# A change to a kernel

A Trainium2 kernel in raw Bass. Each change is traced through the code before it is run; then its result is given, and at the end why.

## The inputs

From the reference program:

~~~python
D_MODEL = 1024
BATCH = 1
SEQ = 1024
DEPTH = 1
CONV_WIDTH = D_MODEL // 2
CONV_K = 3
N_HEADS = 4
HEAD_DIM = D_MODEL // 16
V_DIM = 2 * HEAD_DIM
ATTN_WIDTH = N_HEADS * V_DIM
N_BRANCH = 2
D_FF = 4 * D_MODEL
Q_BLOCK = 128
EPS = 1e-6
IN_WIDTH = 3 * CONV_WIDTH + 3 * ATTN_WIDTH + N_BRANCH * D_MODEL
kernel_name = "hybrid_shortconv_diffattn_alibi_encoder"
_drawn_inputs = setup_inputs
def setup_inputs(seed: int = 0) -> dict:
    key = jax.random.key(seed)
    ks = jax.random.split(key, 12)
    f32 = jnp.float32
    n = lambda k, shp: jax.random.normal(k, shp, dtype=f32)
    return {
        "x": n(ks[0], (BATCH, SEQ, D_MODEL)),
        "w_in": n(ks[1], (DEPTH, D_MODEL, IN_WIDTH)) * D_MODEL ** -0.5,
        "b_gate": 0.01 * n(ks[2], (DEPTH, N_BRANCH, D_MODEL)),
        "conv_w": n(ks[3], (DEPTH, CONV_K, CONV_WIDTH)) * CONV_K ** -0.5,
        "w_conv_out": n(ks[4], (DEPTH, CONV_WIDTH, D_MODEL)) * CONV_WIDTH ** -0.5,
        "lambda_qk": 0.1 * n(ks[5], (DEPTH, 4, HEAD_DIM)),
        "subln_g": 1.0 + 0.02 * n(ks[6], (DEPTH, V_DIM)),
        "w_attn_out": n(ks[7], (DEPTH, ATTN_WIDTH, D_MODEL)) * ATTN_WIDTH ** -0.5,
        "w_o": n(ks[8], (DEPTH, D_MODEL, D_MODEL)) * D_MODEL ** -0.5,
        "norm_g": 1.0 + 0.02 * n(ks[9], (DEPTH, 4, D_MODEL)),
        "w_ff1": n(ks[10], (DEPTH, D_MODEL, D_FF)) * D_MODEL ** -0.5,
        "w_ff2": n(ks[11], (DEPTH, D_FF, D_MODEL)) * D_FF ** -0.5,
    }
def setup_inputs(seed=0):
    import zlib
    import numpy as np
    out = dict(_drawn_inputs(seed))
    spreads = {}
    factors = {'b_gate': 8.0, 'subln_g': 5.575}
    for name, (base, spread) in spreads.items():
        noise = np.random.default_rng([zlib.crc32(name.encode()), seed]).standard_normal(out[name].shape)
        drawn = base * np.exp(spread * noise) if base else spread * noise
        out[name] = __import__('jax').numpy.asarray(drawn.astype(out[name].dtype))
    for name, factor in factors.items():
        out[name] = (out[name] * factor).astype(out[name].dtype)
    return out
~~~

## The kernel

This version passes the check below. Parts that the changes do not touch are left out, as marked.

~~~python
from contextlib import ExitStack
import concourse.bass as bass
from concourse import mybir
ALU = mybir.AluOpType
ACT = mybir.ActivationFunctionType
F32 = mybir.dt.float32
F32R = mybir.dt.float32r
P = 128
D = 1024
S = 1024
KT = D // P
TT = S // P
HALF = 512
NH = S // HALF
CONV_K = 3
CT = D // 2 // P
HEADS = 4
HD = D // 16
QB = S // P
FF = 4 * D
FP = FF // P
FFC = 4
EPS = 1e-6
LAM_INIT = 0.8 - 0.6
SCALE = HD ** -0.5
SLOPES = [2.0 ** (-8.0 * (h + 1) / HEADS) for h in range(HEADS)]
RING = 2
PAR_G = 0
PAR_B = PAR_G + 4 * KT
PAR_C = PAR_B + 2 * KT
PAR_S = PAR_C + CONV_K * CT
NPAR = PAR_S + 1
COL_H, COL_B, COL_C = 0, CT * P, 2 * CT * P
COL_Q = 3 * CT * P
COL_K = COL_Q + HEADS * P
COL_V = COL_K + HEADS * P
# ... lines 37 to 43 stand in the diff
FIRST_TURN = [x for x in TURN if x not in FROM_LAST_HEAD]
AFTER = [steps("C7 g0 O0 g1 T7 TL7 ZS0 g2 AV1 ZS1 g3 O1 ZS2"), steps("ZS3 OS0 g0 OS1 g1 OS2 g2 OS3 g3")]
PANELS = ["q", "k", "v", "h", "c", "b", "g"]
GATE_PANELS = 2
HEAD_PANELS = len(PANELS) - 1 + GATE_PANELS
HEAD_UNITS = 2 * HEAD_PANELS
GATE_TURNS = 2 * KT // GATE_PANELS
TB = {x: n for n, x in enumerate([x for x in FIRST_TURN if x[0] in ("VT", "T", "AV", "O")]
                                 + [x for x in FROM_LAST_HEAD if x[0] in ("T", "AV", "O")])}
TB_USES = len(TB)
# ... lines 54 to 61 left out
PAIR0, PAIRS = FFC // 2, FP // 2
NPAIR = PAIRS - PAIR0
KH = KT // 2
MIX_ORDER = []
for _p in range(PAIR0, PAIRS - 1):
    MIX_ORDER += [("X1", _p)] + [("X4", _p - 1)] * (_p > PAIR0) + [("Y", _p)] + [("Z2", _p - 1)] * (_p > PAIR0)
    MIX_ORDER += [("X2", _p), ("Z1", _p), ("X3", _p)]
MIX_ORDER += [("X1", PAIRS - 1), ("X4", PAIRS - 2), ("Z2", PAIRS - 2), ("X2", PAIRS - 1), ("Y", PAIRS - 1),
              ("X3", PAIRS - 1), ("Z1", PAIRS - 1), ("X4", PAIRS - 1), ("Z2", PAIRS - 1)]
MIX_AT = {x: n + 1 for n, x in enumerate(MIX_ORDER)}
KEPT = ("F11", "S3", "S2", "F22", "S1", "F12", "S4")
STEPS = PAIRS
Y_STEPS = len(KEPT) * STEPS
X_BANK, Z_BANK = (6, 7, 2, 3), (4, 5, 0, 1)
SLOTS = 4
HT = TT // NH
# ... lines 78 to 84 stand in the diff
def unit_of(i, kind, n, after=False):
    if after:
        return i * (2 * GATE_PANELS) + (2 * HEADS * (len(PANELS) - 1) + n)
    return i * HEAD_UNITS + (2 * PANELS.index(kind) + n)
def panel_of(i, kind, n, after=False, ahead=0):
    per, first = (GATE_PANELS, HEADS * (len(PANELS) - 1)) if after else (HEAD_PANELS, PANELS.index(kind))
    j = first + n // 2 + ahead
    return i * per + j, j % RING, i * (per // RING) + j // RING
def tb_use(i, kind, n):
    return (i - ((kind, n) in FROM_LAST_HEAD)) * TB_USES + TB[kind, n]
def one(ap, i):
    return ap[:, bass.ds(i, 1)].rearrange("p o c -> p (o c)")
def build(nc, x, w_in, b_gate, conv_w, w_conv_out, lambda_qk, subln_g, w_attn_out, w_o, norm_g,
# ... lines 98 to 101 left out
    def sem(name):
        return ctx.enter_context(nc.semaphore(name))
    with ctx:
        with ExitStack() as s0:
            act_hl = [sb("act_hi", [P, KT, S], F32R, s0), sb("act_lo", [P, KT, S], F32R, s0)]
        v12, v22 = sb("v12", [P, STEPS, HALF]), sb("v22", [P, STEPS, HALF])
        with ExitStack() as s0:
            w_raw = [sb(f"w_raw{s}", [P, KT, P], scope=s0) for s in range(RING)]
        f_raw = sb("f_raw", [P, SLOTS, HALF])
# ... lines 111 to 115 left out
        par = sb("par", [P, NPAR + 2])
# ... lines 117 to 124 left out
        neg_lam = par[:, NPAR:NPAR + 1]
        sub_gain = par[:, NPAR + 1:NPAR + 2]
        neg_max, exp_sum, recip = small[:, 0:2], small[:, 2:4], small[:, 4:6]
        weight2, eps, spare, maxima = small[:, 6:7], small[:, 7:8], small[:, 8:9], small[:, 10:12]
        dots, dot_exp, lam_diff = small[:, 12:14], small[:, 14:16], small[:, 16:17]
        with ExitStack() as scope:
            z = sb("z", [P, CT, S], scope=scope)
            o = sb("o", [P, HEADS, S], scope=scope)
            with ExitStack() as loop_scope:
                table = sb("alibi", [P, 2 * S - P], scope=loop_scope)
                inner = sb("inner", [P, S + 2], scope=loop_scope)
                with ExitStack() as s1:
                    xn = sb("xn", [P, TT, D], scope=s1)
                    xsq = [sb(f"xsq{s}", [P, D], scope=s1) for s in range(2)]
                    par_rows = sb("par_rows", [NPAR, P], scope=s1)
# ... lines 140 to 185 left out
        with ExitStack() as s7:
            v11, v21 = sb("v11", [P, STEPS, HALF], scope=s7), sb("v21", [P, STEPS, HALF], scope=s7)
            op = [sb(f"op{s}", [P, 4, HALF], F32R, s7) for s in range(SLOTS)]
# ... lines 189 to 191 left out
        hb = v12[:].rearrange("p (t n) c -> p t (n c)", n=NH)
# ... lines 193 to 195 left out
        f_rows = nc.dram_tensor("f_scratch", [len(KEPT), PAIRS, P, HALF], F32, kind="Internal").ap()
# ... lines 197 to 200 left out
        setup = sem("setup")
        vec_setup = sem("vector_setup")
        par_t = sem("par_transposed")
        par_ready = sem("par_ready")
        dots_ready = sem("lambda_dots_ready")
        dot_exp_ready = sem("lambda_exp_ready")
# ... lines 207 to 216 left out
        proj_done = sem("proj_done")
# ... lines 218 to 220 left out
        h_ready = sem("h_ready")
# ... lines 222 to 233 left out
        table_ready = sem("alibi_scaled")
# ... lines 235 to 260 left out
        f_sums, f_kept = sem("f_block_sums"), {n: sem(f"{n}_stored") for n in KEPT}
        t_steps, t_hi, t_split = sem("t_sum_steps"), sem("t_hi"), sem("t_split")
        pair_landed = [sem(f"pair_landed{s}") for s in range(2)]
        s_ready = sem("s_sums_ready")
        w11_hi, w11_split = sem("w11_w12_hi"), sem("w11_w12_split")
        s1_hi, s1_split = sem("s1_w22_hi"), sem("s1_w22_split")
        s2_hi, s2_split = sem("s2_s4_hi"), sem("s2_s4_split")
        s3_hi, s3_split = sem("s3_hi"), sem("s3_split")
        mix_done = sem("mix_done")
        x1_read, x2_read, x3_read, x4_read = (sem(f"x{n}_read") for n in (1, 2, 3, 4))
# ... lines 271 to 277 stand in the diff
        v_hi, v_split, f_hi, f_split = sem("v_hi"), sem("v_split"), sem("f_hi"), sem("f_split")
        step_done, y_done = sem("step_done"), sem("y_tile_done")
        c1_read, c22_read, c2_read = sem("c1_read"), sem("z1_read"), sem("c2_read")
        c21_sum, c22_sum, c11_sum = sem("c21_sum"), sem("c22_sum"), sem("c11_sum")
        sum_ya_ready, bias_y_ready = sem("sum_ya_ready"), sem("bias_y_ready")
        g3_landed = sem("last_gain_landed")
        sum_y_ready, dev_y_ready, inv_y_ready = sem("sum_y_ready"), sem("y_deviation_ready"), sem("y_inverse_ready")
        y_scaled, y_ready = sem("y_scaled"), sem("y_ready")
        h_landed = sem("h_landed")
        stored = sem("stored")
# ... lines 288 to 308 left out
        def panel_read(j):
            return max(FF1_ORDER.index((j, h)) for h in range(NH)) + 1
# ... lines 311 to 319 left out
        def f_block(name, p):
            name = {"S1": "F21", "S2": "F11"}.get(name, name)
            if name in ("S3", "S4"):
                return staging[1] if name == "S3" else s4_out[:]
            if p == 0:
                j, h = {"F11": (0, 0), "F12": (0, 1), "F21": (1, 0), "F22": (1, 1)}[name]
                return row(w_raw1[j])[:, half_cols[h]]
            k = ("F11", "F22", "F12", "F21").index(name)
# ... lines 328 to 330 left out
        def f_made(eng, name, p):
            if name in F_SUMS:
                eng.wait_ge(f_sums, 4 * p + F_SUMS.index(name) + 1)
            elif p < PAIR0:
                j, h = {"F11": (0, 0), "F12": (1, 0), "F21": (0, 1), "F22": (1, 1)}[name]
                eng.wait_ge(f_ready, FF1_ORDER.index((2 * p + j, h)) + 1)
            else:
                eng.wait_ge({"F11": f11_ready, "F12": f21_ready, "F21": f12_ready, "F22": f22_ready}[name], p - PAIR0 + 1)
        v_block = (v11, v12, v12, v12, v11, v21, v22)
        block = ctx.enter_context(nc.Block())
        @block.sync
        def _(sp):
# ... lines 343 to 403 left out
            def keep(name, p):
                f_made(sp, name, p)
                sp.dma_start(f_rows[KEPT.index(name), p], f_block(name, p)).then_inc(f_kept[name], 16)
# ... lines 407 to 409 left out
            keep("F11", 0)
            keep("F12", 0)
            sp.wait_ge(w_split, P_FF + FFC)
            pair_load(PAIR0)
            for name in ("F22", "S3", "S1", "S2", "S4"):
                keep(name, 0)
            keep("F11", 1)
            for name in ("F11", "F12", "F22", "S1", "S2"):
# ... lines 418 to 420 left out
            for name in ("S3", "F22", "S1", "S2", "F12", "S4"):
                keep(name, 1)
            def f_load(n):
                m, kt = divmod(n, STEPS)
                if n >= SLOTS:
                    sp.wait_ge(f_split, n - SLOTS + 1)
                    sp.wait_ge(f_kept[KEPT[m]], 16 * PAIRS)
                else:
                    sp.wait_ge(f_kept["F11"], 16 * (PAIRS - 2))
                sp.dma_start(f_raw[:, n % SLOTS], f_rows[m, kt]).then_inc(fr_landed[n % SLOTS], 16)
            v_rows = w2_t.rearrange("p (k n) c -> p k n c", n=2)
            def v_load(block, odd, h, first, count, semaphore):
                sp.dma_start(block[:, first:first + count], v_rows[:, first:first + count, odd, half_cols[h]]
                             ).then_inc(semaphore, 16)
            for p in range(PAIR0, PAIRS):
                if p > PAIR0:
                    keep("F22", p - 1)
                    keep("S3", p - 1)
                if p == PAIRS - 1:
                    for name in ("S1", "S2", "F12", "S4"):
                        keep(name, p - 1)
                    sp.wait_ge(mix_done, MIX_AT["X2", p])
                    for n in range(2):
                        v_load(v11, 0, 0, 4 * n, 4, v11_landed[n])
                keep("F11", p)
                if PAIR0 < p < PAIRS - 1:
                    for name in ("S1", "S2", "F12", "S4"):
                        keep(name, p - 1)
# ... lines 449 to 452 left out
                if p + 3 <= PAIRS:
                    sp.wait_ge(s2_split, p - PAIR0 + 2)
                    sp.wait_ge(s3_split, p - PAIR0 + 2)
                    if p + 3 < PAIRS:
                        pair_load(p + 3)
                    else:
                        for n in range(SLOTS):
                            f_load(n)
            p = PAIRS - 1
            sp.wait_ge(mix_done, MIX_AT["Z1", p])
            for n in range(2, 4):
# ... lines 464 to 490 stand in the diff
                    sp.wait_ge(h_stored, 16 * TT)
                    for t in range(TT):
                        h_load(t)
                elif n in FINISH_AT:
                    store(Y_ROWS[FINISH_AT.index(n)])
            for t in Y_ROWS[HT:]:
                store(t)
            sp.wait_ge(stored, 16 * TT)
        @block.gpsimd
        def _(pool):
            nc.gpsimd.memset(ident[:], 1.0).then_inc(setup, 1)
            pool.wait_ge(setup, 1)
            nc.gpsimd.affine_select(out=ident[:], in_=ident[:], compare_op=ALU.is_equal, fill=0.0, base=0,
                                    pattern=[[-1, P]], channel_multiplier=1).then_inc(setup, 1)
            nc.gpsimd.memset(ones[:], 1.0).then_inc(setup, 1)
            nc.gpsimd.iota(table[:], [[-1, 2 * S - P]], base=S - P, channel_multiplier=1,
                           allow_small_or_imprecise_dtypes=True).then_inc(setup, 1)
            nc.gpsimd.memset(inner[:], 0.0).then_inc(setup, 1)
# ... lines 509 to 511 left out
            for p in range(PAIRS):
                f_made(pool, "F11", p)
                f_made(pool, "F21", p)
                wait(pool, f_kept["S3"], 16 * p)
                f_sum("S3", p, "S3", "F11", "F21", ALU.subtract)
                f_made(pool, "F22", p)
                pool.wait_ge(f_sums, 4 * p + 1)
                f_sum("S1", p, "S1", "F21", "F22", ALU.add)
                pool.wait_ge(f_sums, 4 * p + 2)
                pool.wait_ge(f_kept["F11"], 16 * (p + 1))
                f_sum("S2", p, "S2", "S1", "F11", ALU.subtract)
                f_made(pool, "F12", p)
                pool.wait_ge(f_sums, 4 * p + 3)
                wait(pool, f_kept["S4"], 16 * p)
                f_sum("S4", p, "S4", "F12", "S2", ALU.subtract)
        @block.tensor
        def _(pe):
# ... lines 529 to 538 left out
            pe.wait_ge(setup, 3)
            nc.tensor.transpose(psum[:, 7, 0:NPAR], par_rows[:], ident[0:NPAR, 0:NPAR]).then_inc(par_t, 1)
# ... lines 541 to 549 left out
            def walk(i, steps, after=False):
                for kind, n in steps:
# ... lines 552 to 610 left out
            walk(0, FIRST_TURN[:1])
            turn_x(1)
            walk(0, FIRST_TURN[1:])
            with pe.Fori(1, HEADS) as i:
                walk(i, TURN)
            walk(HEADS, AFTER[0], True)
            walk(HEADS + 1, AFTER[1], True)
# ... lines 618 to 620 left out
            with pe.Fori(HEADS + len(AFTER), GATE_TURNS) as i:
                walk(i, [("g", n) for n in range(GATE_UNITS)], True)
# ... lines 623 to 689 left out
            def mix(bank, stat, moving, first, last):
                terms = [(kt, a, b) for kt in range(KH) for a, b in PASSES]
                for n, (kt, a, b) in enumerate(terms):
                    mm = nc.tensor.matmul(bank, stat(a, kt), moving(b)[:, kt], start=(first and n == 0),
                                          stop=(last and n == len(terms) - 1), skip_group_check=True)
                mm.then_inc(mix_done, 1)
            for kind, p in MIX_ORDER:
                i, s = p - PAIR0, p % 2
                x_bank, y_bank, z_bank = psum[:, s], psum[:, 2 + s], psum[:, 4 + s]
                if kind == "X1":
                    pe.wait_ge(w11_split, i + 1)
                    if i < 2:
                        pe.wait_ge(relu_done, FF_RING.index(s) + 1)
# ... lines 703 to 705 left out
                elif kind == "Y":
                    if i < 2:
                        pe.wait_ge(relu_done, FF_RING.index(2 + s) + 1)
# ... lines 709 to 711 left out
                elif kind == "X2":
# ... lines 713 to 717 left out
                elif kind == "Z1":
                    pe.wait_ge(s3_split, i + 1)
                    if i < 2:
                        pe.wait_ge(relu_done, FF_RING.index(4 + s) + 1)
# ... lines 722 to 746 left out
            def y_step(m, kt, t):
                n = m * STEPS + kt
                for a, b in PASSES:
                    mm = nc.tensor.matmul(psum[:, (X_BANK, Z_BANK)[m % 2][t]], op[n % SLOTS][:, 2 + a, token_cols(t)],
                                          op[n % SLOTS][:, b], start=(m in (0, 1, 5) and kt == 0 and (a, b) == PASSES[0]),
                                          stop=(m in (3, 5, 6) and kt == STEPS - 1 and (a, b) == PASSES[-1]),
# ... lines 753 to 757 left out
            for m in range(len(KEPT)):
                last = m == len(KEPT) - 1
                for kt in range(STEPS - SLOTS if last else STEPS):
                    operands(m * STEPS + kt)
# ... lines 762 to 766 left out
                if last:
                    for t in range(HT):
                        for kt in range(STEPS - SLOTS, STEPS):
                            if t == 0:
                                operands(m * STEPS + kt)
# ... lines 772 to 774 left out
        def _(act):
            for src, a, b in ((norm_g, PAR_G, PAR_B), (b_gate, PAR_B, PAR_C), (conv_w, PAR_C, PAR_S)):
                act.dma_start(par_rows[a:b, :], src.rearrange("l n (k c) -> (l n k) c", c=P)).then_inc(par_landed, 16)
            act.dma_start(par_rows[PAR_S:NPAR, :], subln_g).then_inc(par_landed, 16)
# ... lines 779 to 794 left out
            def u_hi_parts(h):
                for kt in range(KT):
                    n = h * KT + kt
                    act.wait_ge(xt_done, n + 1)
                    nc.scalar.activation(act_hl[0][:, kt, half_cols[h]], psum[:, SB + n % 4], ACT.Copy,
                                         scale=par[:, PAR_G + kt:PAR_G + kt + 1]).then_inc(u_hi, 1)
            row_sum(0)
            row_sum(2)
            act.wait_ge(vec_setup, 1)
# ... lines 804 to 806 left out
            act.wait_ge(par_ready, 1)
# ... lines 808 to 814 left out
            nc.scalar.activation(dot_exp, dots, ACT.Exp).then_inc(dot_exp_ready, 1)
            def walk(i, steps, after=False):
                for kind, n in steps:
# ... lines 818 to 847 left out
                    elif kind in "XM":
                        c = "MX".index(kind)
                        act.wait_ge(max_ready, i * (2 * QB) + (2 * n + 2 - c))
                        nc.scalar.activation(e[c][:], e[c][:], ACT.Exp, scale=SCALE, bias=neg_max[:, c:c + 1],
# ... lines 852 to 859 left out
                        nc.scalar.activation(dev[:], psum[:, TBK], ACT.Square).then_inc(osq_ready, 1)
                    elif kind == "O":
                        act.wait_ge(tb_done, tb_use(i, kind, n) + 1)
                        nc.scalar.activation(dev[:], psum[:, TBK], ACT.Sqrt, bias=eps, scale=1.0 / (2 * HD)
                                             ).then_inc(tb_free, 1)
                    elif kind == "ZS":
                        act.wait_ge(z_ready, NH * HEADS)
                        act.wait_ge(s_read, QB * HEADS)
                        nc.scalar.activation(z_hl[0][:, n], z[:, n], ACT.Copy).then_inc(zhi_ready, 1)
                    elif kind == "OS":
                        act.wait_ge(tb_free, HEADS * TB_USES)
                        act.wait_ge(o_scaled, 2 * n + 2)
                        nc.scalar.activation(o_hl[0][:, n], o[:, n], ACT.Copy).then_inc(ohi_ready, 1)
            walk(0, FIRST_TURN)
            with act.Fori(1, HEADS) as i:
                walk(i, TURN)
            for n, steps in enumerate(AFTER):
                walk(HEADS + n, steps, True)
            nc.scalar.preload_act_table(ACT.Tanh)
            with act.Fori(HEADS + len(AFTER), GATE_TURNS) as i:
                walk(i, [("g", n) for n in range(GATE_UNITS)], True)
            nc.scalar.preload_act_table(ACT.Sqrt)
            with act.Fori(0, KT // RING - 1) as i:
                for j in range(RING):
                    act.wait_ge(br_done, i * (4 * RING) + (4 * j + 4))
# ... lines 885 to 927 left out
            def hidden(n):
                act.wait_ge(ff1_done, n + 1)
                j, h = FF1_ORDER[n]
                slot = f_block({(0, 0): "F11", (1, 0): "F12", (0, 1): "F21", (1, 1): "F22"}[j % 2, h], j // 2)
# ... lines 932 to 969 left out
            def x1_copy(p):
                i = p - PAIR0
                act.wait_ge(mix_done, MIX_AT["X1", p])
                wait(act, f11_sum, i)
                nc.scalar.activation(x1_sum[:], psum[:, p % 2], ACT.Copy).then_inc(x1_read, 1)
            def x2_copy(p):
                i = p - PAIR0
                act.wait_ge(mix_done, MIX_AT["X2", p])
                wait(act, f21_sum, i)
                nc.scalar.activation(x2_sum[:], psum[:, p % 2], ACT.Copy).then_inc(x2_read, 1)
            def x3_copy(p):
                i = p - PAIR0
                act.wait_ge(mix_done, MIX_AT["X3", p])
                wait(act, f22_sum, i)
                nc.scalar.activation(x3_sum[:], psum[:, p % 2], ACT.Copy).then_inc(x3_read, 1)
            def f12(p):
                i = p - PAIR0
                act.wait_ge(mix_done, MIX_AT["X4", p])
                if p > PAIR0:
                    act.wait_ge(f_kept["S1"], 16 * p)
# ... lines 990 to 995 left out
            def step_hi(n):
                m, kt = divmod(n, STEPS)
                if n < 2:
                    act.wait_ge(mix_done, MIX_AT["Z2", PAIRS - 2])
                elif n < SLOTS:
                    act.wait_ge(mix_done, len(MIX_ORDER))
                else:
                    act.wait_ge(step_done, n - SLOTS + 1)
# ... lines 1004 to 1007 left out
                elif m == 5:
                    act.wait_ge(v21_landed, 32)
                nc.scalar.activation(op[n % SLOTS][:, 0], v_block[m][:, kt], ACT.Copy).then_inc(v_hi, 1)
                act.wait_ge(fr_landed[n % SLOTS], 16 * (n // SLOTS + 1))
                nc.scalar.activation(op[n % SLOTS][:, 2], f_raw[:, n % SLOTS], ACT.Copy).then_inc(f_hi, 1)
            def y_keep(m, t):
                act.wait_ge(step_done, (m + 1) * STEPS)
# ... lines 1015 to 1091 left out
            for p in range(PAIR0, PAIRS - 1):
                x1_copy(p)
                w11_hi_part(p + 1)
                if p > PAIR0:
                    f12(p - 1)
                    s1_hi_part(p + 1)
                    x2_copy(p)
                    s2_hi_part(p + 1)
                    s3_hi_part(p + 1)
                    x3_copy(p)
# ... lines 1102 to 1109 stand in the diff
            f12(PAIRS - 2)
            x2_copy(PAIRS - 1)
            x3_copy(PAIRS - 1)
            for n in range(2):
                step_hi(n)
            f12(PAIRS - 1)
            for n in range(2, Y_STEPS):
                step_hi(n)
                m, k = divmod(n, STEPS)
                if 1 <= m <= 3 and SLOTS - 1 <= k < SLOTS - 1 + HT:
                    y_keep(m - 1, k - SLOTS + 1)
                elif n + 2 in FINISH_AT:
                    y_square(FINISH_AT.index(n + 2))
# ... lines 1123 to 1127 left out
        def _(dve):
            vec = nc.vector
            def lo_part(dst_hl, idx, src, semaphore, gain=None):
                hi, lo = dst_hl[0][idx].bitcast(F32), dst_hl[1][idx]
                if gain is None:
                    return vec.tensor_tensor(lo, src, hi, ALU.subtract).then_inc(semaphore, 1)
                return vec.scalar_tensor_tensor(out=lo, in0=src, scalar=gain, in1=hi, op0=ALU.mult,
                                                op1=ALU.subtract).then_inc(semaphore, 1)
            def split_lo(panel, slot):
                dve.wait_ge(w_hi, panel + 1)
                vec.tensor_tensor(w_hl[slot][1][:], w_raw[slot][:], w_hl[slot][0][:].bitcast(F32), ALU.subtract
                                  ).then_inc(w_split, 1)
            vec.memset(eps, EPS).then_inc(vec_setup, 1)
            def row_sum(t):
                dve.wait_ge(x_landed[t], 16)
                wait(dve, row_sums[1], t // 2)
                vec.tensor_tensor_reduce(out=xsq[1][:], in0=xn[:, t], in1=xn[:, t], scale=1.0, scalar=0.0,
                                         op0=ALU.mult, op1=ALU.add, accum_out=stats[:, t:t + 1]
                                         ).then_inc(row_sums[1], 1)
            def scale_rows(h):
# ... lines 1148 to 1151 left out
                for t in range(4 * h, 4 * h + 4):
                    vec.tensor_scalar(xn[:, t], xn[:, t], stats[:, TT + t:TT + t + 1], None, ALU.mult
                                      ).then_inc(xn_ready, 1)
            def u_lo_parts(h):
                for kt in range(KT):
                    n = h * KT + kt
                    dve.wait_ge(u_hi, n + 1)
                    lo_part(act_hl, (slice(None), kt, half_cols[h]), psum[:, SB + n % 4], u_ready,
                            par[:, PAR_G + kt:PAR_G + kt + 1])
# ... lines 1161 to 1163 left out
            vec.tensor_copy(par[:, 0:NPAR], psum[:, 7, 0:NPAR]).then_inc(par_ready, 1)
            scale_rows(0)
            split_lo(0, 0)
            row_sum(5)
            u_lo_parts(0)
            row_sum(7)
            scale_rows(1)
            u_lo_parts(1)
            dve.wait_ge(lqk_landed, 16)
            for c in range(2):
                wait(dve, dots_ready, c)
                vec.tensor_tensor_reduce(out=lq_junk[:], in0=lqk[:, 2 * c], in1=lqk[:, 2 * c + 1], scale=1.0,
# ... lines 1176 to 1192 stand in the diff
                        h = n % NH
                        u = unit_of(i, kind, n, after)
                        cols = half_cols[h]
                        if kind in "qk":
                            dve.wait_ge(qk_hi, i * 4 + (2 * "qk".index(kind) + h + 1))
                            for c in range(2):
                                hi = (q_st if kind == "q" else k_st)[c][own[c], cols].bitcast(F32)
                                lo = q_st[c][other[c], cols] if kind == "q" else k_lo[own[c], cols]
                                ins = vec.tensor_tensor(lo, psum[own[c], h], hi, ALU.subtract)
                            ins.then_inc(qk_ready, 1)
                        elif kind == "c":
# ... lines 1204 to 1206 left out
                            vec.tensor_tensor(span, psum[:, h], span, ALU.mult).then_inc(c_ready, 1)
                            if h == 1:
                                for tap in range(CONV_K):
                                    wc = par[:, bass.ds(i + (PAR_C + tap * CT), 1)]
                                    win = inner[:, tap:tap + S]
                                    if tap == 0:
                                        dve.wait_ge(c_ready, i * 2 + 2)
                                        vec.tensor_scalar(one(z, i), win, wc, None, ALU.mult).then_inc(taps, 1)
                                    else:
                                        dve.wait_ge(taps, i * CONV_K + tap)
                                        vec.scalar_tensor_tensor(out=one(z, i), in0=win, scalar=wc, in1=one(z, i),
                                                                 op0=ALU.mult, op1=ALU.add).then_inc(taps, 1)
                        elif kind == "b":
                            dve.wait_ge(proj_done, u + 1)
                            dve.wait_ge(taps, i * CONV_K + CONV_K)
                            vec.tensor_tensor(one(z, i)[:, cols], psum[:, h], one(z, i)[:, cols], ALU.mult
                                              ).then_inc(z_ready, 1)
                        if (kind, n) == (("g", 0) if after else ("c", 0)):
                            wait(dve, gate_ready, i * GATE_UNITS)
                            vec.tensor_scalar(gate_bias[:], par[:, bass.ds(i * GATE_PANELS + PAR_B, GATE_PANELS)], 0.5,
                                              None, ALU.mult).then_inc(bias_ready, 1)
                        if h == 1:
                            split_lo(*panel_of(i, kind, n, after, RING)[:2])
                    elif kind in "XM":
                        c = "MX".index(kind)
                        if (kind, n) == ("X", 0) and not isinstance(i, int):
                            vec.tensor_scalar(table[:], table[:], SLOPES[1] / SLOPES[0], None, ALU.mult
                                              ).then_inc(table_ready, 1)
                        if (kind, n) == ("X", 0):
                            dve.wait_ge(table_ready, i + 1)
# ... lines 1237 to 1245 left out
                        vec.tensor_tensor_reduce(
                            out=e[c][:], in0=psum[:, SB + 2 * c:SB + 2 * c + 2].rearrange("p b c -> p (b c)"),
                            in1=table[:, start:start + S], scale=1.0, scalar=-3.0e38, op0=ALU.add, op1=ALU.max,
                            accum_out=maxima[:, c:c + 1]).then_inc(read, 1)
                        dve.wait_ge(read, i * QB + (n + 1))
                        vec.tensor_scalar(neg_max[:, c:c + 1], maxima[:, c:c + 1], -SCALE, None, ALU.mult
                                          ).then_inc(max_ready, 1)
                    elif kind == "C":
# ... lines 1254 to 1257 left out
                        vec.tensor_scalar(weight2, recip[:, 1:2], neg_lam, None, ALU.mult).then_inc(combine, 1)
                        dve.wait_ge(combine, blk * 3 + 2)
                        vec.tensor_scalar(e[1][:], e[1][:], weight2, None, ALU.mult).then_inc(combine, 1)
                        dve.wait_ge(combine, blk * 3 + 3)
                        vec.scalar_tensor_tensor(out=e[0][:], in0=e[0][:], scalar=recip[:, 0:1], in1=e[1][:],
                                                 op0=ALU.mult, op1=ALU.add).then_inc(a_ready, 1)
# ... lines 1264 to 1270 left out
                    elif kind == "AV":
                        dve.wait_ge(osq_ready, i * 2 - n + 1)
                        vec.tensor_scalar(one(o, i - n)[:, half_cols[n]], psum[:, TBK], 1.0, None, ALU.mult
                                          ).then_inc(tb_free, 1)
                    elif kind == "O":
                        k = i * 2 + (n - 2)
                        dve.wait_ge(tb_free, tb_use(i, kind, n) + 1)
                        vec.reciprocal(dev[:], dev[:]).then_inc(orstd_ready, 1)
                        dve.wait_ge(orstd_ready, k + 1)
                        span = one(o, i - 1)[:, half_cols[n]]
                        vec.scalar_tensor_tensor(out=span, in0=span, scalar=sub_gain, in1=dev[:], op0=ALU.mult,
                                                 op1=ALU.mult).then_inc(o_scaled, 1)
                    elif kind == "ZS":
                        dve.wait_ge(zhi_ready, n + 1)
                        lo_part(z_hl, (slice(None), n), z[:, n], zlo_ready)
# ... lines 1286 to 1292 stand in the diff
                walk(HEADS + n, steps, True)
            with dve.Fori(HEADS + len(AFTER), GATE_TURNS) as i:
                walk(i, [("g", n) for n in range(GATE_UNITS)], True)
            def merge(i, j, side):
                for h in range(NH):
                    n = NH * j + h
                    for br in range(2):
                        if br == 0:
                            dve.wait_ge(gate_landed[h], i * (16 * RING) + 16 * (j + 1))
                        dve.wait_ge(br_done, i * (4 * RING) + (2 * n + br + 1))
                        vec.scalar_tensor_tensor(out=prod[br][:], in0=gate_in[h][:, br], scalar=1.0,
                                                 in1=psum[:, 2 * h + br], op0=ALU.add, op1=ALU.mult
# ... lines 1305 to 1308 left out
                    vec.tensor_tensor(prod[2][:], prod[0][:], prod[1][:], ALU.add).then_inc(merge_steps, 1)
# ... lines 1310 to 1312 left out
                    vec.tensor_scalar(hi, prod[2][:], 0.5, None, ALU.mult).then_inc(merge_steps, 1)
                    dve.wait_ge(merge_steps, i * (4 * RING) + (2 * n + 2))
                    vec.scalar_tensor_tensor(out=lo, in0=prod[2][:], scalar=0.5, in1=hi.bitcast(F32),
                                             op0=ALU.mult, op1=ALU.subtract).then_inc(merged_ready, 1)
            def w_o_lo(k):
# ... lines 1318 to 1321 left out
                vec.tensor_tensor(wo_hl[1][h][:, span], wide(panel % RING), wo_hl[0][h][:, span].bitcast(F32),
                                  ALU.subtract).then_inc(w_split, 1)
# ... lines 1324 to 1332 left out
            def first_bias(t):
                dve.wait_ge(sum_a_ready, t + 1)
                vec.tensor_scalar(bias_a[:, t:t + 1], sum_a[:, t:t + 1], 1.0 / D, EPS, ALU.mult, ALU.add
                                  ).then_inc(bias_a_ready, 1)
            def residual(t):
# ... lines 1338 to 1343 left out
                vec.scalar_tensor_tensor(out=tmp[:, t % 2],
                                         in0=psum[:, WO_BANK[t]:WO_BANK[t] + 2].rearrange("p b c -> p (b c)"),
                                         scalar=inv1[:, t:t + 1], in1=gains[:, 0], op0=ALU.mult, op1=ALU.mult
# ... lines 1347 to 1349 left out
                vec.tensor_tensor(xh[:, t], xh[:, t], tmp[:, t % 2], ALU.add).then_inc(rows_ready, 1)
            def normed(t):
# ... lines 1352 to 1354 left out
                vec.scalar_tensor_tensor(out=tmp[:, t % 2], in0=xh[:, t], scalar=inv2[:, t:t + 1], in1=gains[:, 1],
                                         op0=ALU.mult, op1=ALU.mult).then_inc(un_ready, 1)
# ... lines 1357 to 1360 left out
            def t_sum(n, k):
                u = lambda a, r, c: u_part(a, r, c).bitcast(F32)
                wait(dve, t_steps, T_SUM_AT[n] - (3 if n in (1, 3) else 2) + k)
                if n == 1:
                    step = ((t_sum1, u(0, 1, 2), u(0, 1, 1), ALU.subtract), (t_sum2, u(1, 1, 2), u(1, 1, 1), ALU.subtract),
                            (t_sum1, t_sum1[:], t_sum2[:], ALU.add))[k]
                elif n == 3:
                    step = ((t_sum2, u(1, 2, 2), u(1, 1, 2), ALU.subtract), (t_sum3, u(0, 2, 2), u(0, 1, 2), ALU.subtract),
                            (t_sum3, t_sum3[:], t_sum2[:], ALU.add))[k]
                elif n == 2:
                    step = ((t_sum2, u(0, 2, 2), t_sum1[:], ALU.subtract), (t_sum2, t_sum2[:], u(1, 2, 2), ALU.add))[k]
                else:
                    if k == 0:
                        dve.wait_ge(t_split, T_SPLIT_AT[2])
                    step = ((t_sum2, u(0, 2, 1), t_sum2[:], ALU.subtract), (t_sum2, t_sum2[:], u(1, 2, 1), ALU.add))[k]
                out_ap, in0, in1, how = step
                vec.tensor_tensor(out_ap[:], in0, in1, how).then_inc(t_steps, 1)
            def t_lo(n):
                dve.wait_ge(t_hi, T_SPLIT_AT[n])
                if n == 4:
                    for name in ("F11", "F12", "F22", "S1", "S2"):
# ... lines 1382 to 1385 left out
                vec.tensor_tensor(lo, src[:], hi.bitcast(F32), ALU.subtract).then_inc(t_split, 1)
            def s3_s1(p):
# ... lines 1388 to 1391 left out
                vec.tensor_tensor(s3_raw[:], raw[0][:, 0:KH], raw[1][:, 0:KH], ALU.subtract).then_inc(s_ready, 1)
                dve.wait_ge(s_ready, 4 * i + 1)
                vec.tensor_tensor(raw[1][:, 0:KH], raw[1][:, 0:KH], raw[1][:, KH:KT], ALU.add).then_inc(s_ready, 1)
            def w11_lo(p):
                dve.wait_ge(w11_hi, p - PAIR0 + 1)
                vec.tensor_tensor(w_hl[p % 2][1][:], raw_set(p)[0][:], w_hl[p % 2][0][:].bitcast(F32), ALU.subtract
                                  ).then_inc(w11_split, 1)
            def s2_s4(p):
# ... lines 1400 to 1403 left out
                vec.tensor_tensor(raw[0][:, 0:KH], raw[1][:, 0:KH], raw[0][:, 0:KH], ALU.subtract).then_inc(s_ready, 1)
                dve.wait_ge(s_ready, 4 * i + 3)
                vec.tensor_tensor(raw[0][:, KH:KT], raw[0][:, KH:KT], raw[0][:, 0:KH], ALU.subtract
                                  ).then_inc(s_ready, 1)
            def s1_lo(p):
                dve.wait_ge(s1_hi, p - PAIR0 + 1)
                mix = mix_hl[p % 2]
                vec.tensor_tensor(mix[1][:, 2 * KH:4 * KH], raw_set(p)[1][:], mix[0][:, 2 * KH:4 * KH].bitcast(F32),
                                  ALU.subtract).then_inc(s1_split, 1)
            def s2_lo(p):
                dve.wait_ge(s2_hi, p - PAIR0 + 1)
                mix = mix_hl[p % 2]
                vec.tensor_tensor(mix[1][:, 0:2 * KH], raw_set(p)[0][:], mix[0][:, 0:2 * KH].bitcast(F32),
                                  ALU.subtract).then_inc(s2_split, 1)
            def s3_lo(p):
                dve.wait_ge(s3_hi, p - PAIR0 + 1)
                vec.tensor_tensor(s3_hl[p % 2][1][:], s3_raw[:], s3_hl[p % 2][0][:].bitcast(F32), ALU.subtract
                                  ).then_inc(s3_split, 1)
            def f_sum(p, name, part, part_ready, bank, chain_done, summed, ready, free=()):
# ... lines 1423 to 1428 left out
                vec.tensor_tensor(dst, psum[:, bank], part[:], ALU.add).then_inc(summed, 1)
                dve.wait_ge(summed, i + 1)
                vec.scalar_tensor_tensor(out=dst, in0=dst, scalar=0.0, in1=dst, op0=ALU.max, op1=ALU.mult
                                         ).then_inc(ready, 1)
            def f11(p):
                free = [(f_kept["S2"], 16 * (p - 1)), (f_sums, 4 * (p - 1))] if p - 2 >= PAIR0 else ()
                f_sum(p, "F11", x1_sum, x1_read, 2 + p % 2, "Y", f11_sum, f11_ready, free)
            def f22(p):
                free = [(f_kept["F22"], 16 * p), (f_sums, 4 * (p - 1) + 2)] if p > PAIR0 else ()
                f_sum(p, "F22", x3_sum, x3_read, 4 + p % 2, "Z1", f22_sum, f22_ready, free)
            def f21(p):
                free = [(f_kept["F12"], 16 * p), (f_sums, 4 * p)] if p > PAIR0 else ()
                f_sum(p, "F12", x2_sum, x2_read, 4 + p % 2, "Z2", f21_sum, f21_ready, free)
            def step_lo(n):
                m, kt = divmod(n, STEPS)
                slot = op[n % SLOTS]
                dve.wait_ge(v_hi, n + 1)
                vec.tensor_tensor(slot[:, 1], v_block[m][:, kt], slot[:, 0].bitcast(F32), ALU.subtract
                                  ).then_inc(v_split, 1)
                dve.wait_ge(f_hi, n + 1)
                vec.tensor_tensor(slot[:, 3], f_raw[:, n % SLOTS], slot[:, 2].bitcast(F32), ALU.subtract
                                  ).then_inc(f_split, 1)
            def v_sum(k, kt):
# ... lines 1452 to 1458 stand in the diff
                    dve.wait_ge(v_sums, V_SUM_AT[0, kt])
                else:
                    dve.wait_ge(v_split, (k - 1) * STEPS + kt + 1)
                    if k == 3:
                        dve.wait_ge(v21_landed, 32)
                vec.tensor_tensor(dst[:, kt], in0[:, kt], in1[:, kt], ALU.subtract).then_inc(v_sums, 1)
            def y_sum(k, t):
                m = 3 + k
                part, ready, summed = ((y1[:, t, half_cols[0]], c2_read, c21_sum), (y1[:, t, half_cols[1]], c22_read, c22_sum),
                                       (c1[:, t], c1_read, c11_sum))[k]
                dve.wait_ge(step_done, (m + 1) * STEPS)
                dve.wait_ge(ready, t + 1)
                vec.tensor_tensor(part, psum[:, (X_BANK, Z_BANK)[m % 2][t]], part, ALU.add).then_inc(summed, 1)
# ... lines 1472 to 1505 left out
                t_sum(1, k)
            w1_lo(2)
            for k in range(3):
                t_sum(3, k)
            w1_lo(3)
            for k in range(2):
                t_sum(2, k)
            s3_s1(PAIR0)
            t_lo(3)
# ... lines 1515 to 1524 stand in the diff
                if p + 1 < PAIRS:
                    s3_s1(p + 1)
                    w11_lo(p + 1)
# ... lines 1528 to 1535 stand in the diff
                    for k in range(2):
                        t_sum(4, k)
                    t_lo(4)
                s2_s4(p + 1)
                if p > PAIR0:
                    f21(p - 1)
# ... lines 1542 to 1548 stand in the diff
                dve.wait_ge(dev_y_ready, i + 1)
                vec.reciprocal(inv_y[:, t:t + 1], dev_y[:, t:t + 1]).then_inc(inv_y_ready, 1)
                dve.wait_ge(inv_y_ready, i + 1)
                if i == 0:
                    dve.wait_ge(g3_landed, 16)
                inv = inv_y[:, t:t + 1]
                if i < HT:
                    vec.scalar_tensor_tensor(out=y1[:, n], in0=y1[:, n], scalar=inv, in1=g3[:], op0=ALU.mult,
                                             op1=ALU.mult).then_inc(y_scaled, 1)
                else:
                    for h, src in enumerate((c1[:, n], psum[:, X_BANK[n]])):
                        ins = vec.scalar_tensor_tensor(out=y1[:, n, half_cols[h]], in0=src, scalar=inv,
                                                       in1=g3[:, half_cols[h]], op0=ALU.mult, op1=ALU.mult)
# ... lines 1562 to 1564 left out
                vec.tensor_tensor(hb[:, t], hb[:, t], y1[:, n], ALU.add).then_inc(y_ready, 1)
            def second_bias(t):
                dve.wait_ge(sum_ya_ready, t + 1)
                vec.tensor_scalar(bias_y[:, t:t + 1], sum_y[:, t:t + 1], 1.0 / D, EPS, ALU.mult, ALU.add
                                  ).then_inc(bias_y_ready, 1)
            for n in range(2, Y_STEPS):
                step_lo(n)
                m, k = divmod(n, STEPS)
                for at, k_sum, kt in V_SUMS:
                    if at == n:
                        v_sum(k_sum, kt)
                if m >= 4 and SLOTS - 1 <= k < SLOTS - 1 + HT:
                    y_sum(m - 4, k - SLOTS + 1)
                elif n in FINISH_AT:
                    finish_rows(FINISH_AT.index(n))
# ... lines 1580 to 1599 left out
~~~

## The check

Each version is built for the chip and then run in the instruction-level simulator with its race detector on. The run must end, and the outputs must be finite and agree with the reference within bounds. A version can fail by a data race, a semaphore race, a deadlock, NaN or inf, wrong values, a read of memory that it has not written, or a refusal by the build. The simulator fills memory that was never written with NaN and refuses most reads of bytes that still belong to an earlier tile. The race detector takes semaphore waits and drains, with what follows from them, as order. Queue order serves between TensorE's matmuls and transposes, except in the row-tile case below; on another engine it does not order a compute instruction's write after an earlier compute instruction's read, whatever the distance. It also counts as data races, when nothing orders them, two engines on one PSUM bank and 32-partition quadrant, reads included; two matmuls from different row tiles of one tiling mode into one bank and quadrant; and two Pool instructions in which different Q7 cores both read or both write the same 16 partitions, the cores being counted from each operand's start partition. A wait on an engine's compute instruction covers its earlier compute instructions. Most reads of SBUF or PSUM bytes last written under another tensor's name are refused, padding included.

## Change 1, to the kernel above

~~~diff
--- before.py
+++ after.py
@@ -37,7 +37,7 @@
 COL_G = COL_V + HEADS * P
 def steps(text):
     return [(word[:-1], int(word[-1])) for word in text.split()]
-TURN = steps("C7 q0 O0 q1 T7 TL7 k0 AV1 k1 v0 O1 v1 S0 h0 VT0 X0 M0 C0 h1 S1 X1 T0 M1 TL0 C1 c0 S2 X2 T1 M2 "
+TURN = steps("C7 q0 O0 q1 T7 TL7 k0 AV1 k1 v0 O1 v1 S0 VT0 h0 X0 M0 C0 h1 S1 X1 T0 M1 TL0 C1 c0 S2 X2 T1 M2 "
              "TL1 C2 c1 S3 X3 b0 T2 M3 TL2 C3 b1 S4 X4 g0 T3 M4 TL3 C4 g1 AV0 S5 X5 T4 M5 TL4 C5 g2 S6 X6 T5 "
              "M6 TL5 C6 g3 S7 X7 T6 M7 TL6")
 FROM_LAST_HEAD = steps("C7 O0 T7 TL7 AV1 O1")
@@ -78,7 +78,7 @@
 Y_ROWS = tuple(range(HT, TT)) + tuple(range(HT))
 FINISH_AT = tuple(5 * STEPS + 8 + 5 * i for i in range(HT))
 F_SUMS = ("S3", "S1", "S2", "S4")
-V_SUMS = sorted([(kt + 5, 0, kt) for kt in range(STEPS)] +
+V_SUMS = sorted([(kt + 9, 0, kt) for kt in range(STEPS)] +
                 [(k * STEPS - 1 + kt, k, kt) for k in range(1, 4) for kt in range(STEPS)])
 V_SUM_AT = {(k, kt): n + 1 for n, (_, k, kt) in enumerate(V_SUMS)}
 PASSES = ((0, 0), (0, 1), (1, 0))
@@ -271,7 +271,7 @@
         f11_sum, f22_sum, f21_sum = sem("f11_sum"), sem("f22_sum"), sem("f21_sum")
         f11_ready, f22_ready, f21_ready, f12_ready = (sem(f"f{n}_ready") for n in (11, 22, 21, 12))
         v11_landed = [sem(f"v11_landed{n}") for n in range(4)]
-        v12_landed = [sem(f"v12_landed{n}") for n in range(2)]
+        v12_landed = [sem(f"v12_landed{n}") for n in range(4)]
         v21_landed, v22_landed = sem("v21_landed"), sem("v22_landed")
         fr_landed = [sem(f"f_landed{s}") for s in range(SLOTS)]
         v_sums = sem("v_block_sums")
@@ -464,27 +464,29 @@
                 v_load(v11, 0, 0, 4 * n, 4, v11_landed[n])
             keep("F22", p)
             sp.wait_ge(mix_done, MIX_AT["X4", p])
-            v_load(v12, 0, 1, 0, STEPS // 2, v12_landed[0])
-            for name in ("S3", "S1", "S2", "F12", "S4"):
+            f_load(SLOTS)
+            keep("S3", p)
+            f_load(SLOTS + 1)
+            for name in ("S1", "S2", "F12", "S4"):
                 keep(name, p)
-            f_load(SLOTS)
-            v_load(v12, 0, 1, STEPS // 2, STEPS // 2, v12_landed[1])
             def h_load(t):
                 sp.dma_start(hb[:, t], h_rows[t]).then_inc(h_landed, 16)
             def store(t):
                 sp.wait_ge(y_ready, Y_ROWS.index(t) + 1)
                 sp.dma_start(out_tiles[:, t], hb[:, t]).then_inc(stored, 16)
-            for n in range(SLOTS + 1, Y_STEPS):
+            for n in range(SLOTS + 2, Y_STEPS):
                 f_load(n)
-                if n in (8, 10):
-                    v_load(v22, 1, 1, (n - 8) // 2 * (STEPS // 2), STEPS // 2, v22_landed)
-                elif n in (16, 20):
-                    if n == 16:
+                if n in (6, 7, 8, 9):
+                    v_load(v12, 0, 1, 4 * (n - 6), 4, v12_landed[n - 6])
+                elif n in (11, 14):
+                    v_load(v22, 1, 1, (n - 11) // 3 * (STEPS // 2), STEPS // 2, v22_landed)
+                elif n in (24, 28):
+                    if n == 24:
                         sp.wait_ge(mix_done, len(MIX_ORDER))
                         for name in KEPT:
                             sp.wait_ge(f_kept[name], 16 * PAIRS)
-                    v_load(v21, 1, 0, (n - 16) // 4 * (STEPS // 2), STEPS // 2, v21_landed)
-                elif n == 24:
+                    v_load(v21, 1, 0, (n - 24) // 4 * (STEPS // 2), STEPS // 2, v21_landed)
+                elif n == 32:
                     sp.dma_start(g3[:], norm_g[:, 3].to_broadcast([P, D])).then_inc(g3_landed, 16)
                 elif n == 4 * STEPS + SLOTS:
                     sp.wait_ge(v_split, 4 * STEPS)
@@ -1102,8 +1104,8 @@
                 else:
                     x2_copy(p)
                     t_hi_part(4)
+                    x3_copy(p)
                     s1_hi_part(p + 1)
-                    x3_copy(p)
                     s2_hi_part(p + 1)
                     s3_hi_part(p + 1)
             x1_copy(PAIRS - 1)
@@ -1176,17 +1178,6 @@
                                          scalar=0.0, op0=ALU.mult, op1=ALU.add, accum_out=dots[:, c:c + 1]
                                          ).then_inc(dots_ready, 1)
             split_lo(1, 1)
-            dve.wait_ge(par_ready, 1)
-            vec.tensor_scalar(sub_gain, par[:, PAR_S:NPAR], 1.0 - LAM_INIT, None, ALU.mult).then_inc(vec_setup, 1)
-            dve.wait_ge(setup, 5)
-            vec.scalar_tensor_tensor(out=table[:], in0=table[:], scalar=-1.0, in1=table[:], op0=ALU.mult,
-                                     op1=ALU.min).then_inc(vec_setup, 1)
-            dve.wait_ge(vec_setup, 3)
-            vec.tensor_scalar(table[:], table[:], SLOPES[0] / SCALE, None, ALU.mult).then_inc(table_ready, 1)
-            dve.wait_ge(dot_exp_ready, 1)
-            vec.tensor_tensor(lam_diff, dot_exp[:, 1:2], dot_exp[:, 0:1], ALU.subtract).then_inc(vec_setup, 1)
-            dve.wait_ge(vec_setup, 4)
-            vec.tensor_scalar(neg_lam, lam_diff, -LAM_INIT, None, ALU.add).then_inc(vec_setup, 1)
             def walk(i, steps, after=False):
                 for kind, n in steps:
                     if kind in PANELS:
@@ -1286,7 +1277,20 @@
                     elif kind == "OS":
                         dve.wait_ge(ohi_ready, n + 1)
                         lo_part(o_hl, (slice(None), n), o[:, n], olo_ready)
-            walk(0, FIRST_TURN)
+            first = FIRST_TURN.index(("v", 0))
+            walk(0, FIRST_TURN[:first])
+            dve.wait_ge(par_ready, 1)
+            vec.tensor_scalar(sub_gain, par[:, PAR_S:NPAR], 1.0 - LAM_INIT, None, ALU.mult).then_inc(vec_setup, 1)
+            dve.wait_ge(setup, 5)
+            vec.scalar_tensor_tensor(out=table[:], in0=table[:], scalar=-1.0, in1=table[:], op0=ALU.mult,
+                                     op1=ALU.min).then_inc(vec_setup, 1)
+            dve.wait_ge(vec_setup, 3)
+            vec.tensor_scalar(table[:], table[:], SLOPES[0] / SCALE, None, ALU.mult).then_inc(table_ready, 1)
+            dve.wait_ge(dot_exp_ready, 1)
+            vec.tensor_tensor(lam_diff, dot_exp[:, 1:2], dot_exp[:, 0:1], ALU.subtract).then_inc(vec_setup, 1)
+            dve.wait_ge(vec_setup, 4)
+            vec.tensor_scalar(neg_lam, lam_diff, -LAM_INIT, None, ALU.add).then_inc(vec_setup, 1)
+            walk(0, FIRST_TURN[first:])
             with dve.Fori(1, HEADS) as i:
                 walk(i, TURN)
             for n, steps in enumerate(AFTER):
@@ -1452,7 +1456,7 @@
                 dst, in0 = ((v11, v12), (v12, v22), (v12, v22), (v12, v21))[k]
                 in1 = (v11, v12, v11, v12)[k]
                 if k == 0:
-                    dve.wait_ge(v12_landed[kt // (STEPS // 2)], 16)
+                    dve.wait_ge(v12_landed[kt // 4], 16)
                     dve.wait_ge(v_split, kt + 1)
                 elif k == 1:
                     dve.wait_ge(v22_landed, 32)
@@ -1515,10 +1519,10 @@
             w11_lo(PAIR0)
             s2_s4(PAIR0)
             t_lo(2)
-            s1_lo(PAIR0)
+            s2_lo(PAIR0)
             s3_lo(PAIR0)
             t_lo(1)
-            s2_lo(PAIR0)
+            s1_lo(PAIR0)
             for p in range(PAIR0, PAIRS):
                 if p > PAIR0:
                     f22(p - 1)
@@ -1528,8 +1532,9 @@
                 if p == PAIRS - 1:
                     f21(p - 1)
                     f11(p)
-                    for n in range(2):
-                        step_lo(n)
+                    step_lo(0)
+                    f22(p)
+                    step_lo(1)
                     break
                 f11(p)
                 if p == PAIR0:
@@ -1542,7 +1547,6 @@
                 s1_lo(p + 1)
                 s2_lo(p + 1)
                 s3_lo(p + 1)
-            f22(PAIRS - 1)
             f21(PAIRS - 1)
             def finish_rows(i):
                 t, n = Y_ROWS[i], i % HT
~~~

### Trace

1. The hunks in order.
 - TURN: `h0 VT0` becomes `VT0 h0`, for every engine that walks it.
 - V_SUMS: the k=0 sums move from step kt+5 to kt+9. This touches v11, v12, `v_sums` and V_SUM_AT.
 - `v12_landed`: 2 semaphores become 4.
 - SP tail: f_load(4) and f_load(5) go among the last keeps. v12 loads in four pieces after f_load 6 to 9, v22 after 11 and 14, v21 after 24 and 28, g3 after 32.
 - ACT, p = PAIR0: x3_copy goes before s1_hi_part(p+1).
 - DVE: the setup block (sub_gain, table, neg_lam) moves behind the first q and k steps.
 - v_sum: the v12 wait is indexed by kt // 4.
 - DVE prologue: s1_lo and s2_lo change places.
 - DVE end: f22(15) moves between step_lo(0) and step_lo(1).

2. TURN. Do any numbers depend on the place of VT0? `unit_of` and `panel_of` use PANELS.index, not TURN. TB numbers only VT, T, AV and O words, and h is none of these, so VT0 still precedes T0 and every `tb_use` keeps its value. Projection order v1, h0 is unchanged. VT0 needs v data, and v0 and v1 precede it in both texts. The VT and h bodies are left out. Nothing printed in the numbering ties them together, so the swap carries no visible fault.

3. DVE setup move. FIRST_TURN without the last-head words starts q0 q1 k0 k1 v0, so `FIRST_TURN[:first]` is those four. The printed q/k branch reads psum, q_st and k_st and writes q_st and k_lo, then split_lo. It reads no table, sub_gain or neg_lam. Are the counts kept? vec_setup is 1 from eps, 2 sub_gain, 3 table, 4 lam_diff, 5 neg_lam; the waits for 3 and 4 travel with the block. The printed ACT wait is `vec_setup, 1`, met early. dot_exp_ready comes from ACT before its walk. The first reader of table is X0, which waits `table_ready, i + 1` = 1; X0 and C0 come after v0, hence after the block in program order. No cycle arises, since q/k production on PE and ACT shows no need of table.

4. V_SUMS. STEPS = 16. The k=0 entries sit at n = 9..24 and the k=1 entries at 15..30. At n=9, v_sum(0,0) does v11[0] = v12[0] − v11[0], waiting v12_landed[0] and v_split ≥ 1. At n=15, v_sum(1,0) waits V_SUM_AT[0,0] = 1. At n=24 the sort puts (24,0,15) before (24,1,9); v_sum(1,15) comes at 30. So each k=1 follows its k=0, and its wait is met by an earlier DVE increment. k=2 starts at n=31 and overwrites v12[0] from v22 and v11, waiting v_split ≥ 17. v11's next block use is m=4, n=64, long after the last k=0 sum at 24. The ACT waits for m=1 to 3 are partly left out, but V_SUM_AT is recomputed from the same list.

5. v12 loads. v12 takes the space of act_hi, which was freed in an earlier scope. Can a DMA overwrite an operand of Z2(15)? The first piece follows f_load(6), which waits f_split ≥ 3. That is step 2, and ACT's step_hi(2) waits `mix_done, len(MIX_ORDER)`, so all mixing is over. This order is stronger than the old X4 wait. Piece j = kt // 4 covers kt 4j..4j+3, as the DVE wait says. The last piece follows f_load(9), f_split ≥ 6, and is needed at n=21. Each piece has its own semaphore and one DMA, so 16 means landed.

6. v22, v21, g3. The second v22 half is issued after f_load(14), f_split ≥ 11; v_sum(1,0) needs 32 at n=15, after step_lo(15). f_load(15) follows on SP without waiting for that sum, so there is no cycle. v21 follows f_load(24) and f_load(28), with the mix_done and f_kept waits kept; it is needed at n=47. g3 is issued after n=32, and FINISH_AT starts at 88. Each is later than before, so earlier readers of those bytes stay protected.

7. SP tail: can f_load(4) or f_load(5) block the keeps that others need? f_load(4) waits f_split ≥ 1 and f_kept["F11"] ≥ 256; keep("F11",15) is already issued. step_lo(0) follows f21(14) and f11(15), whose frees are f_kept F12 ≥ 224, S2 ≥ 224 and f_sums ≥ 56, all from p ≤ 13. It needs ACT step_hi(0), hence v11's first piece and f_load(0), both issued earlier. keep("S3",15) needs F21, made by ACT f12(15), which follows step_hi(1) and waits X4(15) and f_kept["S1"] ≥ 240 (p = 14, kept). f_load(5) waits f_split ≥ 2, from step_lo(1), behind f22(15). None of these waits for S1, S2, F12 or S4 of p = 15. Overwriting f_raw slots 0 and 1 is covered by f_split, which follows f_hi. No deadlock.

8. f22(15) early. It waits x3_read, Z1(15), f_kept F22 ≥ 240 and f_sums ≥ 4·14+2 = 58. F22 of p = 14 is kept at the top of SP's last iteration. Pool's S1 for p = 14 needs F21 and F22 of 14, made already. keep("F22",15) now waits for less DVE work than before. f21(15) still follows f22(15), so bank 5 is read for Z1 before Z2's sum.

9. ACT at p = 2. x3_copy(2) waits mix_done ≥ 5 (X1, Y, X2, Z1, X3). X3 comes before X1(3) on PE, so s1_hi(3) is not required for it. x2_copy(2), which empties the same X bank, still precedes. f22_sum needs 0. DVE t_lo(4) needs t_hi_part(4), also still ahead. No cycle.

10. DVE prologue: s2_lo, s3_lo, t_lo(1), s1_lo. The s2_hi source was made by s2_s4(PAIR0) just before. Does a wait on s2_split for pair 2 still cover s1_lo's read of raw[1] before pair_load refills that set? The printed refill waits counts of 2 or more, where the loop order s1, s2, s3 holds. The load of pair 4 lies in left-out lines. If it is in the p = 2 iteration, keep("F11",2) precedes it and waits f11_ready ≥ 1; f11(2) follows s1_lo(2) on DVE, and that covers the read. X3's operand wait is also left out; if it is s1_split ≥ 1, t_lo(1) is covered too, being earlier. If it leant only on X2's s2_split, it would race, and no printed line shows that.

11. Build: two more semaphores; the full list is not printed. No buffer shape changes.

12. Forecast: no certain fault. The riskiest new access is the later v12 DMA into old operand space, closed by step_hi(2)'s `act.wait_ge(mix_done, len(MIX_ORDER))` through f_split ≥ 3. What remains is a race in the reordered prologue through unseen waits. A pass is expected.

Verdict before the run: it passes the check (chance of passing: 84 in 100).

### Result

The version failed with a data race.

~~~text
RaceCondition: Single-core race (core 0)
WRITE(inner) without proper synchronization with prior op WRITE(inner) which is Pool instruction #10, but this WRITE is only synchronized with Pool instructions through #8.
Prior Instruction I-1001 :  PL Memset out=[dt.float32@inner_set:[[1026, 128], [1, 1026]]] mode=Const constant=0  update:S[setup]++1
Current Instruction I-6832 : ACT Activation wait:S[proj_done]>=7 out=[dt.float32@inner_set+1:[[1026, 128], [1, 512]]] in=[dt.float32@psum_set:[[4096, 128], [1, 512]], 0, 1, 0] func=ActivationFunctionType.Copy  update:S[h_ready]++1
~~~

## Trying a fix

Pool instruction #10, I-1001, is the memset of `inner`, the fifth `setup` increment. ACT's I-6832 writes `inner` columns 1 to 512 for h0, whose unit is 6, hence `proj_done` >= 7. Its order reaches only Pool #8, by count the memset of `ones` behind `pe.wait_ge(setup, 3)`. Before the change DVE waited for `setup` 5 ahead of its walk. The `split_lo` calls at q1 and k1, for panels v and h, came later and likely carried that order through `w_split`, PE and `proj_done`. Moving the setup block behind k1 removed it. ACT needs the fifth increment before h0. A wait on ACT supplies it directly and keeps the DVE move. DVE's own c and tap accesses still follow its moved wait, so they need no mend.

~~~diff
--- before.py
+++ after.py
@@ -873,4 +873,5 @@
                         act.wait_ge(o_scaled, 2 * n + 2)
                         nc.scalar.activation(o_hl[0][:, n], o[:, n], ACT.Copy).then_inc(ohi_ready, 1)
+            act.wait_ge(setup, 5)
             walk(0, FIRST_TURN)
             with act.Fori(1, HEADS) as i:
~~~

ACT's walk, and so every write of `inner` in it, now follows the memset's own increment. The five Pool setup instructions wait for nothing from ACT, so no cycle arises, and DVE already waits for the same count. No buffer, semaphore or total changes. The remaining risk is a second fault that this one hid, most likely in the swapped `s1_lo` and `s2_lo` prologue or the late loads, where some waits are not printed. Chance of passing: 80 in 100.

The patched version passed the check.

The run confirms that the wait on ACT closes the race and that the rest of the change passes with it; the patched version was not run on a chip. It cures the fault. ACT's q0 to v1 steps now also wait for `setup` 5, which they do not need; the wait would serve as well directly before h0. The path through `w_split` rests partly on left-out lines, as the try's "likely" says.

## Why change 1 failed

The rule, that only waits and drains, with what follows from them, order two engines, comes from the check's text; the Trainium skill's architecture page likewise says engines synchronize only through semaphores. What protected `inner` before was a wait on another engine, inherited through later increments. On a chip a late memset would zero h columns; whether Pool could be that late is not run.

The trace in hindsight. Step 3 went wrong. It asked who reads `table`, `sub_gain` and `neg_lam`, counted `vec_setup`, and let the waits travel with the block. It never asked what `dve.wait_ge(setup, 5)` ordered beyond the block. The block itself needs only the fourth increment, the iota; a count larger than that pointed to another user. `inner` is read by the taps in the c step, and `h_ready` with panel h names its likely writer.

Step 2 treated the h swap as harmless, which still stands. Step 12's expected pass rested on step 3, and it ranked the v12 DMA as the riskiest new access while the fault lay in `inner`. Its possible race in the reordered `s2_lo`, `s3_lo`, `s1_lo` prologue did not appear: the patched version keeps that order and passes the check.

To carry over. When a wait is moved later on one engine, list every instruction its count covers and every other engine that inherited the order through later increments. Then check that accesses released before the wait's new place are still ordered, by a wait of their own or through another wait whose order they inherit.
